# A change to a kernel

A Trainium2 kernel in raw Bass. Each change is traced through the code before it is run; then its result is given, and at the end why.

## The inputs

From the reference program:

~~~python
D_MODEL = 1024
BATCH = 1
SEQ = 1024
DEPTH = 1
DEC_BATCH = 1
DEC_SEQ = 512
PAST_LEN = 128
HEAD_DIM = 64
HEADS_PER_GROUP = 4
GROUPS = ((128, 1), (512, 4), (2048, 16))
N_GROUPS = len(GROUPS)
N_ATT_HEADS = N_GROUPS * HEADS_PER_GROUP
ATT_W = N_ATT_HEADS * HEAD_DIM
ATT_OUT = HEADS_PER_GROUP * HEAD_DIM
F_GROUPS = 6
F_CH = 128
F_W = F_GROUPS * F_CH
IN_W = 3 * ATT_W + F_W
NUM_BUCKETS = 32
MAX_DISTANCE = 1024
N_EXPERTS = 16
CAPACITY_FACTOR = 2
D_FF = 2048
N_BRANCH = 2
EPS = 1e-6
NEG = -1e30
kernel_name = "hybrid_dilated_fnet_ec_encoder"
_drawn_inputs = setup_inputs
def setup_inputs(seed: int = 0) -> dict:
    key = jax.random.key(seed)
    ks = jax.random.split(key, 16)
    f32 = jnp.float32
    def nrm(k, shape, scale):
        return jax.random.normal(k, shape, f32) * scale
    return {
        "x_prompt": nrm(ks[0], (BATCH, SEQ, D_MODEL), 1.0),
        "x_sample": nrm(ks[1], (DEC_BATCH, DEC_SEQ, D_MODEL), 1.0),
        "rel_bias": nrm(ks[2], (NUM_BUCKETS, N_ATT_HEADS), 0.5),
        "norm1_g": 1.0 + nrm(ks[3], (DEPTH, D_MODEL), 0.02),
        "w_in": nrm(ks[4], (DEPTH, D_MODEL, IN_W), D_MODEL ** -0.5),
        "w_attn_br": nrm(ks[5], (DEPTH, ATT_OUT, D_MODEL), ATT_OUT ** -0.5),
        "w_four_br": nrm(ks[6], (DEPTH, F_W, D_MODEL), F_W ** -0.5),
        "w_gate": nrm(ks[7], (DEPTH, D_MODEL, N_BRANCH * D_MODEL), D_MODEL ** -0.5),
        "b_gate": nrm(ks[8], (DEPTH, N_BRANCH * D_MODEL), 0.02),
        "w_out": nrm(ks[9], (DEPTH, D_MODEL, D_MODEL), D_MODEL ** -0.5),
        "norm2_g": 1.0 + nrm(ks[10], (DEPTH, D_MODEL), 0.02),
        "w_router": nrm(ks[11], (DEPTH, D_MODEL, N_EXPERTS), D_MODEL ** -0.5),
        "w_exp_gate": nrm(ks[12], (DEPTH, N_EXPERTS, D_MODEL, D_FF), D_MODEL ** -0.5),
        "w_exp_up": nrm(ks[13], (DEPTH, N_EXPERTS, D_MODEL, D_FF), D_MODEL ** -0.5),
        "w_exp_down": nrm(ks[14], (DEPTH, N_EXPERTS, D_FF, D_MODEL), D_FF ** -0.5),
        "final_g": 1.0 + nrm(ks[15], (D_MODEL,), 0.02),
    }
def setup_inputs(seed=0):
    import zlib
    import numpy as np
    out = dict(_drawn_inputs(seed))
    spreads = {}
    factors = {'norm1_g': 4.477, 'b_gate': 8.0, 'norm2_g': 3.521, 'final_g': 2.858}
    for name, (base, spread) in spreads.items():
        noise = np.random.default_rng([zlib.crc32(name.encode()), seed]).standard_normal(out[name].shape)
        drawn = base * np.exp(spread * noise) if base else spread * noise
        out[name] = __import__('jax').numpy.asarray(drawn.astype(out[name].dtype))
    for name, factor in factors.items():
        out[name] = (out[name] * factor).astype(out[name].dtype)
    return out
~~~

## The kernel

This version passes the check below. Parts that the changes do not touch are left out, as marked.

~~~python
from collections import namedtuple
from contextlib import ExitStack
import concourse.bass as bass
import numpy as np
from concourse import mybir
F32 = mybir.dt.float32
F32R = mybir.dt.float32r
U32 = mybir.dt.uint32
ALU = mybir.AluOpType
ACT = mybir.ActivationFunctionType
AX = mybir.AxisListType
P = 128
D = 1024
KT = D // P
SEQS = ((0, 1024), (1024, 512))
TOKENS = 1536
NT = TOKENS // P
CH = 512
NCH = TOKENS // CH
HD = 64
HEADS = 4
GROUPS = ((128, 1), (512, 4), (2048, 16))
NG = len(GROUPS)
HALF = 64
GW = HEADS * HD
ATT_W = NG * GW
F_GROUPS = 6
F_W = F_GROUPS * P
BUCKETS = 32
MAX_DISTANCE = 1024
E = 16
CAPS = tuple(2 * n // E for _, n in SEQS)
CAP = sum(CAPS)
FF = 2048
FT = FF // P
EPS = 1e-6
NEG = -1e30
WB = 256
# ... lines 39 to 42 left out
def bucket_of(rel):
    nb = BUCKETS // 2
# ... lines 45 to 48 left out
def bucket_one_hot():
    table = np.zeros((BUCKETS + 1, len(TABLES), TOEP), np.float32)
    place = np.arange(TOEP) - 191
    for i, (g, classes) in enumerate(TABLES):
        dil = GROUPS[g][1]
        seen = (place % classes == 0) & (np.abs(place) <= HALF * classes)
        row = np.where(seen, bucket_of(dil // classes * place), BUCKETS)
# ... lines 56 to 67 left out
def attention_plan(g):
    dil = GROUPS[g][1]
    tiles, values = [], []
    for s, (base, n) in enumerate(SEQS):
        length = n // dil
        if length > P:
            cuts = [0] + list(range(HALF, length, P)) + [length]
            for r in range(dil):
                first = len(values)
                for a, b in zip(cuts, cuts[1:]):
                    values.append((s, r, 1, a, b - a))
                for i in range(length // P):
                    keys = [(first + i + c, cuts[i + c + 1] - cuts[i + c]) for c in range(2)]
                    tiles.append(QueryTile(s=s, r=r, classes=1, q0=i * P, k0=cuts[i], keys=keys,
                                                 bias=cuts[i] - i * P + HALF))
        else:
            classes = P // length
            for r in range(dil // classes):
                values.append((s, r, classes, 0, P))
                tiles.append(QueryTile(s=s, r=r, classes=classes, q0=0, k0=0, keys=[(len(values) - 1, P)], bias=HALF))
    return tiles, values
# ... lines 89 to 93 left out
def encoder(nc, x, rel_bias, norm1_g, w_in, w_attn_br, w_four_br, w_gate, b_gate, w_out, norm2_g,
            w_router, w_eg, w_eu, w_ed, final_g, identity, one_hot, pos_prompt, pos_sample, chan, y):
    ctx = ExitStack()
    with ctx:
        ARENA = 17 * KB
        def at(name, kb, shape, dt=F32):
            return nc.alloc_sbuf_tensor_at(name, list(shape), dt, offset=int(ARENA + kb * KB))
        def sem(name):
            return ctx.enter_context(nc.semaphore(name))
        def sems(name, n):
            return [sem(f"{name}{i}") for i in range(n)]
# ... lines 105 to 111 stand in the diff
        junk = at("junk", 156, [P, D])
        hot = at("hot", 160, [BUCKETS + 1, len(TABLES) * TOEP])
        relx = at("relx", 167, [BUCKETS + 1, len(TABLES) * HEADS, P])
        toep_sb = at("toep_sb", 176, [P, len(TABLES) * HEADS, TOEP])
        qT = at("qT", 128, [P, 2, TOKENS])
        kT = at("kT", 140, [P, 2, TOKENS])
        V = at("V", 152, [P, MAXV, GW])
# ... lines 119 to 123 left out
        u = at("u", 128, [P, NT, WB])
        tabP = at("tabP", 140, [P, 8, 2, 512])
        tabS = at("tabS", 172, [P, 4, 2, 256])
        eo = at("eo", 180, [P, 4, 512])
        fe = at("fe", 188, [P, 2, 512])
        comb = at("comb", 192, [P, 2, NG, AROW])
# ... lines 130 to 160 stand in the diff
        fout = at("fout", 144, [P, 4, D])
        gF = at("gF", 160, [P, D])
        ident = at("ident", 202, [P, P])
        bg = at("bg", 202.5, [P, 2 * KT])
        relb = at("relb", 202.75, [BUCKETS + 1, NG * HEADS])
        wr = at("wr", 203, [P, KT, E])
        stat = at("stat", 203.5, [P, 64])
        negm = at("negm", 203.75, [P, 2, HEADS])
        gate = [at("gateP", 204, [CAPS[0], E]), at("gateS", 204.125, [CAPS[1], E])]
        idx = [at("idxP", 204.25, [CAPS[0], E], U32), at("idxS", 204.375, [CAPS[1], E], U32)]
        idx_in = [at("idx_inP", 204.5, [CAPS[0], 1], U32), at("idx_inS", 204.53125, [CAPS[1], 1], U32)]
        idx_out = [at("idx_outP", 204.5625, [CAPS[0], 1], U32), at("idx_outS", 204.59375, [CAPS[1], 1], U32)]
        ps = ctx.enter_context(nc.psum_tensor("ps", [P, 8, 512], F32))
        toep = nc.dram_tensor("toep", [P, len(TABLES) * HEADS, TOEP], F32, kind="Internal").ap()
# ... lines 175 to 198 stand in the diff
        t_masked, t_mm, t_sb, t_sbD, t_out, t_tab, t_rel = (sem(n) for n in ("t_masked", "t_mm", "t_sb", "t_sbD", "t_out", "t_tab", "t_rel"))
        CONSTS = 6
        with nc.Block() as block:
            @block.sync
            def _(sp):
# ... lines 204 to 209 left out
                sp.dma_start(bg[:, :], b_gate).then_inc(c_loaded, 16)
# ... lines 211 to 213 left out
                with sp.Fori(1, NT // 4) as i:
                    for s in range(4):
                        sp.wait_ge(n_xs, i * 4 + (s - 3))
                        sp.dma_start(xin[:, s, :], x[bass.ds(i * 4 * P + s * P, P), :]).then_inc(x_in_ld[s], 16)
# ... lines 218 to 224 left out
            def _(act):
# ... lines 226 to 233 left out
                def evict(i, s):
                    act.wait_ge(n_T, (i * 4 + s) * 2 + 1)
                    act.activation(xnT[:, 0:4, bass.ds((i * 4 + s) * P, P)], ps[:, 2 * (s % 2), :].rearrange("p (k t) -> p k t", k=4),
                                   ACT.Copy).then_inc(n_evA, 1)
# ... lines 238 to 278 left out
            def _(pe):
                pe.wait_ge(c_loaded, 16 * CONSTS)
                def body(i):
                    for s in range(4):
# ... lines 283 to 287 left out
                        for k in range(KT):
                            mm = pe.transpose(ps[:, 2 * (s % 2) + k // 4, (k % 4) * P:(k % 4 + 1) * P],
# ... lines 290 to 317 left out
        def copy_turned(copy, n, t, half, done):
            widths = [w for _, w in t.keys]
            src = ps[:, 4 + half, :].rearrange("p (h c q) -> p h c q", h=2, c=2)
# ... lines 321 to 326 left out
        with nc.Block() as block:
# ... lines 328 to 352 left out
            def _(pe):
# ... lines 354 to 362 left out
                def project(g):
                    p = 0
                    for b in range(2):
                        n = 3 * g + b
                        pe.wait_ge(w_loaded[b], 16 * (g + 1))
                        for hp in range(2):
                            for c in range(NCH):
                                bank_free(g, p)
                                for k in range(KT):
                                    mm = pe.matmul(ps[:, 6 + p % 2, :], wblk[:, b, k, hp * P:(hp + 1) * P],
# ... lines 373 to 376 left out
                    for s, r, classes, a, w in PLANS[g][1]:
                        bank_free(g, p)
                        for k in range(KT):
                            mm = pe.matmul(ps[0:w, 6 + p % 2, 0:GW], of_class(xnT[:, k, :], s, g, r, classes, a, w),
# ... lines 381 to 385 left out
                def scores(n):
# ... lines 387 to 390 left out
                    for h in range(HEADS):
                        rows = slice(64 * (h % 2), 64 * (h % 2) + 64)
                        mm = pe.matmul(bank_rows(2 * (n % 2) + h % 2, h, w),
# ... lines 394 to 398 left out
                def turn(n):
# ... lines 400 to 404 left out
                    for h in range(HEADS):
                        at_key = 0
                        for c, (_, w) in enumerate(t.keys):
                            mm = pe.transpose(ps[0:w, 4 + h // 2, ((h % 2) * 2 + c) * P:((h % 2) * 2 + c + 1) * P],
# ... lines 409 to 412 left out
                def outputs(n):
# ... lines 414 to 418 left out
                    for h in range(HEADS):
                        for c, (v, w) in enumerate(t.keys):
                            mm = pe.matmul(ps[:, 6 + n % 2, h * HD:(h + 1) * HD], pT[0:w, n % 2, h, c, :],
# ... lines 422 to 460 left out
            def _(dve):
# ... lines 462 to 481 left out
                def outputs(n):
                    dve.wait_ge(o_mm, n + 1)
                    dve.tensor_copy(orow[:, n % 3, 0:GW], ps[:, 6 + n % 2, 0:GW]).then_inc(o_ev, 1)
                for g in range(NG):
                    for hp in range(2):
                        for c in range(NCH):
                            p = 6 + hp * NCH + c
                            dve.wait_ge(p_mm, PB[g] + p + 1)
                            dve.tensor_copy(kT[:, hp, c * CH:(c + 1) * CH], ps[:, 6 + p % 2, :]).then_inc(kv_ev, 1)
                    for v, (s, r, classes, _, w) in enumerate(PLANS[g][1]):
                        p = 12 + v
                        dve.wait_ge(p_mm, PB[g] + p + 1)
                        dve.tensor_copy(V[0:w, v, :], ps[0:w, 6 + p % 2, 0:GW]).then_inc(kv_ev, 1)
# ... lines 495 to 504 left out
        f_tab, f_u, f_uev, f_e, f_eev, f_f, f_fe, f_fo = (sem(n) for n in ("f_tab", "f_u", "f_uev", "f_e", "f_eev", "f_f", "f_fe", "f_fo"))
        a_ld = sems("a_ld", 2)
        a_max, a_w, a_exp, a_at, a_T, a_ev = (sem(n) for n in ("a_max", "a_w", "a_exp", "a_at", "a_T", "a_ev"))
        items = [(c, s) for c in range(F_GROUPS) for s in range(2)]
        u_tiles = [(s, par, j) for s, (_, n) in enumerate(SEQS) for par in range(2) for j in range(n // 2 // P)]
        tabs = (tabP, tabS)
        with nc.Block() as block:
            @block.sync
            def _(sp):
                sp.dma_start(chan_sb[:, :, :], chan).then_inc(f_tab, 16)
                sp.dma_start(tabP[:, :, :, :], pos_prompt.rearrange("(t p) c k -> p t c k", p=P)).then_inc(f_tab, 16)
                sp.dma_start(tabS[:, :, :, :], pos_sample.rearrange("(t p) c k -> p t c k", p=P)).then_inc(f_tab, 16)
                for t in range(NT):
                    if t >= 2:
# ... lines 519 to 527 stand in the diff
                    pe.wait_ge(w_loaded[pair], 16 * 4)
                    for i, (s, par, j) in enumerate(u_tiles):
                        n = pair * NT + i
                        if n >= 2:
                            pe.wait_ge(f_uev, n - 1)
                        base, size = SEQS[s]
                        for k in range(KT):
                            toks = xnT[:, k, base:base + size].rearrange("p (n r) -> p r n", r=2)[:, par, j * P:(j + 1) * P]
                            mm = pe.matmul(ps[:, 4 + n % 2, 0:WB], toks, wblk[:, pair, k, :], start=k == 0, stop=k == KT - 1)
                        mm.then_inc(f_u, 1)
                def positions(i, par):
# ... lines 539 to 541 left out
                    first = (0 if s == 0 else 8) + par * nt
                    for part in range(2):
# ... lines 544 to 546 left out
                        for j in range(nt):
                            mm = pe.matmul(ps[:, part, 0:half], u[:, first + j, (c % 2) * P:(c % 2 + 1) * P],
                                           tabs[s][:, par * nt + j, part, :], start=j == 0, stop=j == nt - 1)
                        mm.then_inc(f_e, 1)
                def over_channels(i, par):
# ... lines 552 to 556 left out
                    for part in range(2):
                        mm = pe.matmul(ps[:, 2 + par, 0:half], chan_sb[:, part, :], eo[:, 2 * par + part, 0:half],
                                       start=part == 0, stop=part == 1)
                    mm.then_inc(f_f, 1)
                def merged(t):
# ... lines 562 to 564 left out
                    for h in range(2):
                        mm = pe.transpose(ps[:, 6, h * P:(h + 1) * P], attk[:, t % 2, h * P:(h + 1) * P], ident[:, :])
                    mm.then_inc(a_T, 1)
# ... lines 568 to 608 left out
            def _(dve):
                def weights(t):
# ... lines 611 to 619 left out
                    dve.tensor_tensor(cw[:, 4:16].rearrange("p (g h) -> p g h", g=NG), b[:, :, GW:GW + HEADS],
                                      cw[:, 0:4].rearrange("p (o h) -> p o h", o=1).broadcast_to([P, NG, HEADS]),
                                      ALU.subtract).then_inc(a_max, 1)
                def merge(t):
# ... lines 624 to 628 left out
                    dve.tensor_tensor(cw[:, 40:44], cw[:, 28:32], cw[:, 32:36], ALU.add).then_inc(a_w, 1)
                    dve.wait_ge(a_w, 6 * t + 3)
                    dve.tensor_tensor(cw[:, 40:44], cw[:, 40:44], cw[:, 36:40], ALU.add).then_inc(a_w, 1)
# ... lines 632 to 638 left out
                    for g in range(NG):
                        o = b[:, g, 0:GW].rearrange("p (h e) -> p h e", h=HEADS)
# ... lines 641 to 644 left out
                    dve.tensor_tensor(b[:, 0, 0:GW], b[:, 0, 0:GW], b[:, 1, 0:GW], ALU.add).then_inc(a_at, 1)
# ... lines 646 to 648 left out
                    dve.tensor_tensor(attk[:, t % 2, :], b[:, 0, 0:GW], b[:, 2, 0:GW], ALU.add).then_inc(a_at, 1)
                def butterfly(i):
# ... lines 651 to 655 left out
                    dve.tensor_tensor(fourT[:, c, base:base + half], fe[:, i % 2, 0:half], ps[:, 3, 0:half], ALU.add).then_inc(f_fo, 1)
                    dve.tensor_tensor(fourT[:, c, base + half:base + size], fe[:, i % 2, 0:half], ps[:, 3, 0:half],
                                      ALU.subtract).then_inc(f_fo, 1)
                for i in range(len(items)):
                    if i:
                        butterfly(i - 1)
                    weights(i)
# ... lines 663 to 734 stand in the diff
        r_T, r_TevA, r_TevD, r_lg, r_sm, r_exp, r_af, r_aT, r_aev = (sem(n) for n in (
            "r_T", "r_TevA", "r_TevD", "r_lg", "r_sm", "r_exp", "r_af", "r_aT", "r_aev"))
        r_top, r_idf, r_iT, r_fin = (sem(n) for n in ("r_top", "r_idf", "r_iT", "r_fin"))
        Row = namedtuple("Row", "out turn logits aff")
        PROMPT_TILES = SEQS[0][1] // P
        lasts = (PROMPT_TILES - 1, NT - 1)
        ROWS = []
        for t in range(NT + 1):
            late = t - 1 in lasts
            skip = lambda n: n in lasts or n < 0
            ROWS.append(Row(out=[t] if t < NT else [], turn=[t - 1] if t else [],
                            logits=[n for n in ((t - 2, t - 1) if late else (t - 2,)) if late or not skip(n)],
                            aff=[n for n in ((t - 3, t - 2, t - 1) if late else (t - 3,))
                                 if n >= 0 and (late or n not in (lasts[0] - 1, lasts[0]))]))
# ... lines 749 to 758 stand in the diff
        with nc.Block() as block:
            @block.sync
            def _(sp):
                sp.dma_start(g2[:, :], norm2_g.partition_broadcast(P)).then_inc(r_g2, 16)
                for t in range(2):
                    sp.dma_start(xres[:, t, :], x[t * P:(t + 1) * P, :]).then_inc(r_x[t], 16)
                for j in range(3):
                    load_unit(sp, 0, j)
                for t in range(NT):
                    rows = slice(t * P, (t + 1) * P)
                    sp.wait_ge(r_xn, t + 1)
                    sp.dma_start(resid[rows, :], xres[:, t % 2, :]).then_inc(r_st[t % 2], 16)
                    sp.dma_start(normed[rows, :], xn2[:, t % 2, :]).then_inc(r_st[t % 2], 16)
                    if t + 2 < NT:
                        sp.wait_ge(r_st[t % 2], 32 * (t // 2 + 1))
                        sp.dma_start(xres[:, t % 2, :], x[(t + 2) * P:(t + 3) * P, :]).then_inc(r_x[t % 2], 16)
                for b in range(2):
                    sp.wait_ge(r_st[b], 32 * (NT // 2))
            @block.tensor
# ... lines 778 to 794 stand in the diff
                        pe.wait_ge(r_TevA, t)
                        pe.wait_ge(r_TevD, t)
                    for k in range(KT):
                        mm = pe.transpose(ps[:, 2 + k // 4, (k % 4) * P:(k % 4 + 1) * P], xn2[:, t % 2, k * P:(k + 1) * P], ident[:, :])
                        if k % 4 == 3:
                            mm.then_inc(r_T, 1)
                def logits(t):
# ... lines 802 to 805 left out
                    for k in range(KT):
                        mm = pe.matmul(ps[:, 4, 0:E], xn2T[:, t % 2, k, :], wr[:, k, :], start=k == 0, stop=k == KT - 1)
                    mm.then_inc(r_lg, 1)
                def turn_aff(t):
# ... lines 810 to 812 left out
                    pe.transpose(ps[0:E, 5, 0:P], atok[:, t % 2, :], ident[:, :]).then_inc(r_aT, 1)
                for row in ROWS:
                    for t in row.out:
                        out(t)
                    for t in row.turn:
                        turn(t)
                    for t in row.logits:
                        logits(t)
                    for t in row.aff:
                        turn_aff(t)
                for s in range(2):
# ... lines 824 to 826 left out
                    pe.transpose(ps[0:cap, 6 + s, E:2 * E], idxf[s][:, :], ident[0:E, 0:E]).then_inc(r_iT, 1)
            @block.scalar
            def _(act):
                def norm(t):
# ... lines 831 to 833 left out
                    act.activation(junk2[:, :], xres[:, t % 2, :], ACT.Square, accum_out=stat[:, 0:1]).then_inc(r_ssq, 1)
# ... lines 835 to 853 left out
            def _(dve):
# ... lines 855 to 891 left out
                def top(s, r):
# ... lines 893 to 897 left out
                    dve.max_index(idxr[s][:, 8 * r:8 * r + 8], v, aff[s][:, :]).then_inc(r_top, 1)
                    dve.wait_ge(r_top, tops[0] + 2)
                    dve.match_replace(aff[s][:, :], v, aff[s][:, :], -1.0).then_inc(r_top, 1)
                    tops[0] += 3
                def as_float(s):
                    dve.wait_ge(r_top, tops[0])
                    dve.tensor_scalar(idxf[s][:, :], idxr[s][:, :], float(SEQS[s][0]), None, ALU.add).then_inc(r_idf, 1)
                rounds = iter(range(CAPS[0] // 8))
                for row in ROWS:
                    for t in row.out:
                        norm(t)
                    for t in row.turn:
                        turned(t)
                    for t in row.logits:
                        softmax(t)
                    for t in row.aff:
                        keep(t)
                    if PROMPT_TILES - 1 in row.aff:
                        dve.wait_ge(r_aev, PROMPT_TILES)
                    if row.out and row.out[0] >= PROMPT_TILES:
# ... lines 918 to 920 left out
                dve.wait_ge(r_aev, NT)
                for r in range(CAPS[1] // 8):
                    top(1, r)
                as_float(1)
                for s in range(2):
                    cap = CAPS[s]
                    dve.wait_ge(r_iT, s + 1)
                    dve.tensor_copy(gate[s][:, :], ps[0:cap, 6 + s, 0:E])
                    dve.tensor_copy(idx[s][:, :], ps[0:cap, 6 + s, E:2 * E]).then_inc(r_fin, 1)
                dve.wait_ge(r_fin, 2)
        SUBS = FT + 8
        AHEAD = 4
        x_idx, x_in, x_T, x_high, x_cut = (sem(n) for n in ("x_idx", "x_in", "x_T", "x_high", "x_cut"))
        w_high, w_cut, w_used = sem("w_high"), sem("w_cut"), sem("w_used")
        gu_low, gu_sum, gu_sig, gu_g, h_done, h_high, h_cut = (sem(n) for n in (
            "gu_low", "gu_sum", "gu_sig", "gu_g", "h_done", "h_high", "h_cut"))
        y_low, y_sum, y_ev, sc_idx, scat = (sem(n) for n in ("y_low", "y_sum", "y_ev", "sc_idx", "scat"))
# ... lines 938 to 944 stand in the diff
        def cut_part(w, q):
            part = w[:, q % AHEAD, :]
            return part.rearrange("p (a n) -> p a n", n=P) if q < FT else part
        with nc.Block() as block:
            @block.sync
            def _(sp):
                load_unit(sp, 0, 3)
                def late(e):
                    for j in range(4, 12):
                        sp.wait_ge(w_cut, e * SUBS + 2 * (j - 3))
                        sp.nop(nofuse=True)
                        load_unit(sp, e, j)
                with sp.Fori(0, E - 1) as e:
                    late(e)
                    for j in range(4):
                        sp.wait_ge(w_cut, e * SUBS + 2 * (j + 9))
                        sp.nop(nofuse=True)
                        load_unit(sp, e + 1, j)
                late(E - 1)
            @block.gpsimd
            def _(pool):
                def pick(dst, e, done, n):
                    for s in range(2):
                        pool.tensor_copy(dst[s][:, :], idx[s][:, bass.ds(e, 1)]).then_inc(done, 1)
                    pool.wait_ge(done, n)
                    pool.nop(nofuse=True)
                def gather(e, n):
                    pick(idx_in, e, x_idx, n)
                    for s in range(2):
                        pool.indirect_dma_start(xg[s][:, :], None, normed, bass.IndirectOffsetOnAxis(ap=idx_in[s][:, 0:1], axis=0)) \
                            .then_inc(x_in, 16)
                def scatter(e, n, before):
                    pool.wait_ge(y_ev, n * 2 + Y_PAIRS)
                    if before is not None:
                        pool.wait_ge(scat, before)
                    pick(idx_out, e, sc_idx, n * 2)
                    for s in range(2):
                        pool.indirect_dma_start(resid, bass.IndirectOffsetOnAxis(ap=idx_out[s][:, 0:1], axis=0), ytok[s][:, :], None,
                                                compute_op=ALU.add).then_inc(scat, 16)
# ... lines 984 to 991 left out
            def _(pe):
                def turn_tokens(n):
                    pe.wait_ge(x_in, (n + 1) * 32)
                    pe.wait_ge(gu_sum, n * FT + GU_PAIRS)
                    for k in range(KT):
                        at_col = (k % 2) * CAP
                        pe.transpose(ps[:, k // 2, at_col:at_col + CAPS[0]], xg[0][:, k * P:(k + 1) * P], ident[:, :])
                        mm = pe.transpose(ps[:, k // 2, at_col + CAPS[0]:at_col + CAP], xg[1][:, k * P:(k + 1) * P],
# ... lines 1000 to 1002 left out
                def gate_up(e):
                    pe.wait_ge(x_cut, (e + 1) * 2)
                    for q in range(FT):
                        pe.wait_ge(w_cut, e * SUBS + (q + 1))
                        pe.wait_ge(gu_sum, e * FT + (q + 1))
                        for part in range(2):
                            bank = 2 * (q % 2) + part
                            for k in range(KT):
# ... lines 1011 to 1013 left out
                                mm = pe.matmul(ps[:, bank, CAP:2 * CAP], wl[:, q % AHEAD, tile], xsplit[:, k, 0, :],
                                               start=False, stop=k == KT - 1)
                        mm.then_inc(w_used, 1)
                def down(e, last):
                    for i in range(8):
# ... lines 1019 to 1024 left out
                        for kk in range(4):
                            k = 4 * (i % 4) + kk
                            cols = slice(kk * CH, (kk + 1) * CH)
                            first, end = k == 0, k == FT - 1
# ... lines 1029 to 1033 left out
                            mm = pe.matmul(sample, hsplit[:, k, H_SAMPLE], wl[:, q % AHEAD, cols], start=False, stop=end)
# ... lines 1035 to 1044 left out
            def _(act):
# ... lines 1046 to 1051 left out
                def high_tokens(n):
                    for b in range(2):
                        act.wait_ge(x_T, n * 2 + (b + 1))
                        for i in range(2):
                            k = 4 * b + 2 * i
                            mm = act.activation(xsplit[:, k:k + 2, 0, :], ps[:, k // 2, 0:2 * CAP].rearrange("p (k t) -> p k t", k=2), ACT.Copy)
# ... lines 1058 to 1218 left out
~~~

## The check

Each version is built for the chip and then run in the instruction-level simulator with its race detector on. The run must end, and the outputs must be finite and agree with the reference within bounds. A version can fail by a data race, a semaphore race, a deadlock, NaN or inf, wrong values, a read of memory that it has not written, or a refusal by the build. The simulator fills memory that was never written with NaN and refuses most reads of bytes that still belong to an earlier tile. The race detector takes semaphore waits and drains, with what follows from them, as order. Queue order serves between TensorE's matmuls and transposes, except in the row-tile case below; on another engine it does not order a compute instruction's write after an earlier compute instruction's read, whatever the distance. It also counts as data races, when nothing orders them, two engines on one PSUM bank and 32-partition quadrant, reads included; two matmuls from different row tiles of one tiling mode into one bank and quadrant; and two Pool instructions in which different Q7 cores both read or both write the same 16 partitions, the cores being counted from each operand's start partition. A wait on an engine's compute instruction covers its earlier compute instructions. Most reads of SBUF or PSUM bytes last written under another tensor's name are refused, padding included.

## Change 1, to the kernel above

~~~diff
--- before.py
+++ after.py
@@ -105,7 +105,7 @@
         xnT = at("xnT", 0, [P, KT, TOKENS])
         attT = at("attT", 48, [P, GW // P, TOKENS])
         fourT = at("fourT", 60, [P, F_GROUPS, TOKENS])
-        wblk = at("wblk", 96, [P, 4, KT, WB])
+        wblk = at("wblk", 96, [P, 3, KT, WB])
         xin = at("xin", 128, [P, 4, D])
         xs = at("xs", 144, [P, 2, D])
         g1 = at("g1", 152, [P, D])
@@ -130,31 +130,40 @@
         attk = at("attk", 198.25, [P, 2, GW])
         cw = at("cw", 200.25, [P, 64])
         chan_sb = at("chan_sb", 200.5, [P, 2, P])
-        mixT = at("mixT", 128, [P, KT, TOKENS])
+        xlow = at("xlow", 0, [P, KT, TOKENS], F32R)
+        alow = at("alow", 48, [P, GW // P, TOKENS], F32R)
+        flow = at("flow", 60, [P, F_GROUPS, TOKENS], F32R)
+        graw = at("graw", 96, [P, 4, KT, P])
+        glow = at("glow", 96, [P, 4, KT, P], F32R)
+        ghigh = at("ghigh", 112, [P, 4, KT, P], F32R)
+        mix0 = at("mix0", 128, [P, KT, CH])
+        xh = at("xh", 144, [P, KT, CH], F32R)
+        ah = at("ah", 160, [P, GW // P, CH], F32R)
+        fh = at("fh", 164, [P, F_GROUPS, CH], F32R)
         sig = at("sig", 176, [P, 2, 2, CH])
         gated = at("gated", 184, [P, 2, 2, CH])
-        xres = at("xres", 48, [P, 2, D])
-        xn2 = at("xn2", 56, [P, 2, D])
-        xn2T = at("xn2T", 64, [P, 2, KT, P])
-        g2 = at("g2", 72, [P, D])
-        aff = [at("affP", 76, [E, 1024]), at("affS", 80, [E, 512])]
-        junk2 = at("junk2", 84, [P, D])
-        vals = [at("valsP", 88, [E, CAPS[0]]), at("valsS", 88.5, [E, CAPS[1]])]
-        idxr = [at("idxrP", 89, [E, CAPS[0]], U32), at("idxrS", 89.5, [E, CAPS[1]], U32)]
-        idxf = [at("idxfP", 90, [E, CAPS[0]]), at("idxfS", 90.5, [E, CAPS[1]])]
-        atok = at("atok", 91, [P, 2, E])
-        raw = at("raw", 0, [P, 4, 16, WB])
-        wh = at("wh", 64, [P, 4, 16 * P], F32R)
-        wl = at("wl", 96, [P, 4, 16 * P], F32R)
-        xsplit = at("xsplit", 128, [P, KT, 2, CAP], F32R)
-        hsplit = at("hsplit", 140, [P, FT, 2 * CAP], F32R)
-        xg = [at("xgP", 164, [CAPS[0], D]), at("xgS", 168, [CAPS[1], D])]
-        ytok = [at("ytokP", 172, [CAPS[0], D]), at("ytokS", 176, [CAPS[1], D])]
-        low = at("low", 180, [P, 2, 2, CAP])
-        gu = at("gu", 183, [P, 2, 2, CAP])
-        sg = at("sg", 186, [P, 2, CAP])
-        sgg = at("sgg", 187.5, [P, 2, CAP])
-        h = at("h", 189, [P, 4, CAP])
+        xres = at("xres", 144, [P, 2, D])
+        xn2 = at("xn2", 152, [P, 2, D])
+        xn2T = at("xn2T", 160, [P, 2, KT, P])
+        g2 = at("g2", 168, [P, D])
+        junk2 = at("junk2", 172, [P, D])
+        aff = [at("affP", 192, [E, 1024]), at("affS", 196, [E, 512])]
+        vals = [at("valsP", 198, [E, CAPS[0]]), at("valsS", 198.5, [E, CAPS[1]])]
+        idxr = [at("idxrP", 199, [E, CAPS[0]], U32), at("idxrS", 199.5, [E, CAPS[1]], U32)]
+        idxf = [at("idxfP", 200, [E, CAPS[0]]), at("idxfS", 200.5, [E, CAPS[1]])]
+        atok = at("atok", 201, [P, 2, E])
+        wh = at("wh", 0, [P, 4, 16 * P], F32R)
+        wl = at("wl", 32, [P, 4, 16 * P], F32R)
+        hsplit = at("hsplit", 64, [P, FT, 2 * CAP], F32R)
+        xg = [at("xgP", 88, [CAPS[0], D]), at("xgS", 92, [CAPS[1], D])]
+        raw = [at(f"raw{i}", kb, [P, 16, WB]) for i, kb in enumerate((96, 112, 176, 128))]
+        ytok = [at("ytokP", 144, [CAPS[0], D]), at("ytokS", 148, [CAPS[1], D])]
+        xsplit = at("xsplit", 152, [P, KT, 2, CAP], F32R)
+        low = at("low", 164, [P, 2, 2, CAP])
+        gu = at("gu", 167, [P, 2, 2, CAP])
+        sg = at("sg", 170, [P, 2, CAP])
+        sgg = at("sgg", 171.5, [P, 2, CAP])
+        h = at("h", 173, [P, 4, CAP])
         ylow = at("ylow", 192, [CAPS[1], 2, CH])
         ysum = at("ysum", 196, [CAPS[1], 2, CH])
         fin = at("fin", 128, [P, 4, D])
@@ -175,24 +184,23 @@
         attrows = nc.dram_tensor("attrows", [NG, TOKENS, AROW], F32, kind="Internal").ap()
         resid = nc.dram_tensor("resid", [TOKENS, D], F32, kind="Internal").ap()
         normed = nc.dram_tensor("normed", [TOKENS, D], F32, kind="Internal").ap()
-        w_loaded = sems("w_loaded", 4)
-        G0, R0 = 12, 24
+        w_loaded = sems("w_loaded", 3)
+        g_loaded = sems("g_loaded", 4)
+        wo_loaded = sem("wo_loaded")
         def in_block(n):
             return (n % 3) * ATT_W + (n // 3) * WB if n < 9 else 3 * ATT_W + (n - 9) * WB
         def load_in_block(sp, n):
             c = in_block(n)
             sp.dma_start(wblk[:, n % 3, :, :], w_in[0, :, c:c + WB].rearrange("(k p) n -> p k n", p=P)) \
               .then_inc(w_loaded[n % 3], 16)
-        def gate_cols(w, first, j):
-            return w[0, :, bass.ds(j * WB + first, WB)].rearrange("(k p) n -> p k n", p=P)
-        def load_gate_block(sp, b, j):
-            if b < 2:
-                sp.dma_start(wblk[:, b, :, :], gate_cols(w_gate, b * D, j)).then_inc(w_loaded[b], 16)
-            else:
-                sp.dma_start(wblk[:, 2, 0:2, :], gate_cols(w_attn_br, 0, j)).then_inc(w_loaded[2], 16)
-                sp.dma_start(wblk[:, 2, 2:8, :], gate_cols(w_four_br, 0, j)).then_inc(w_loaded[2], 16)
-        def gate_block_at(b, j):
-            return (j + 1) * 16 + 64 if b < 2 else (j + 1) * 32 + 64
+        def load_piece(sp, i, d, b):
+            slot = (3 * d + b) % 4
+            for k, end, w, row, col in ((0, 4, w_gate, 0, b * D), (4, 8, w_gate, 4 * P, b * D)) if b < 2 else \
+                                       ((0, 2, w_attn_br, 0, 0), (2, 8, w_four_br, 0, 0)):
+                src = w[0, row:row + (end - k) * P, bass.ds(i * (4 * P) + (col + d * P), P)]
+                sp.dma_start(graw[:, slot, k:end, :], src.rearrange("(k p) n -> p k n", p=P)).then_inc(g_loaded[slot], 16)
+        def w_out_at(k):
+            return fourT[:, k, 0:D] if k < F_GROUPS else attT[:, k - F_GROUPS, 0:D]
         c_loaded, x_in_ld = sem("c_loaded"), sems("x_in_ld", 4)
         n_ssq, n_var, n_std, n_rstd, n_xs = (sem(n) for n in ("n_ssq", "n_var", "n_std", "n_rstd", "n_xs"))
         n_T, n_evA, n_evD = sem("n_T"), sem("n_evA"), sem("n_evD")
@@ -519,9 +527,9 @@
                         sp.wait_ge(a_at, 3 * (t - 1))
                     sp.dma_start(comb[:, t % 2, :, :], attrows[:, t * P:(t + 1) * P, :].rearrange("g p f -> p g f")) \
                       .then_inc(a_ld[t % 2], 16)
-                for b in range(3):
-                    sp.wait_ge(f_u, NT * (b + 1))
-                    load_gate_block(sp, b, 0)
+                sp.wait_ge(f_u, 2 * NT)
+                for m in range(4):
+                    load_piece(sp, 0, m // 3, m % 3)
             @block.tensor
             def _(pe):
                 def channels(pair):
@@ -663,72 +671,143 @@
                     merge(i)
                 butterfly(len(items) - 1)
         m_mm, m_sig, m_gat, m_mix = (sem(n) for n in ("m_mm", "m_sig", "m_gat", "m_mix"))
-        SUB = 2 * NCH
+        g_high, g_cut, t_high, t_cut = (sem(n) for n in ("g_high", "g_cut", "t_high", "t_cut"))
+        QUAD = 4
+        FREE = 2
+        cuts = [(xnT, xh, xlow, k) for k in range(0, KT, 2)] + [(attT, ah, alow, 0)] + \
+               [(fourT, fh, flow, k) for k in range(0, F_GROUPS, 2)]
+        X_CUTS = KT // 2
+        def mix_of(c):
+            return mix0[:, :, :] if c == 0 else xnT[:, :, (c - 1) * CH:c * CH]
         with nc.Block() as block:
             @block.sync
             def _(sp):
-                with sp.Fori(0, KT // 2 - 1) as j:
-                    sp.wait_ge(m_mm, (j + 1) * (4 * SUB))
+                def pieces(c, i, d, before=None):
+                    n = (c * 2 + i) * QUAD + d
                     for b in range(3):
-                        load_gate_block(sp, b, j + 1)
-                sp.dma_start(wblk[:, 3, :, :], gate_cols(w_out, 3 * WB, 0)).then_inc(w_loaded[3], 16)
-                sp.wait_ge(m_mm, (KT // 2) * 4 * SUB)
-                for b in range(3):
-                    sp.dma_start(wblk[:, b, :, :], gate_cols(w_out, b * WB, 0)).then_inc(w_loaded[b], 16)
+                        if before is not None and 3 * before + b < 4:
+                            continue
+                        sp.wait_ge(m_mm, n * 4 - (4, 3, 2)[b])
+                        sp.nop(nofuse=True)
+                        load_piece(sp, i, d, b)
+                for d in range(QUAD):
+                    pieces(0, 0, d, d)
+                for d in range(QUAD):
+                    pieces(0, 1, d)
+                with sp.Fori(0, 2) as i:
+                    for d in range(QUAD):
+                        pieces(1, i, d)
+                for k in range(KT):
+                    pieces(2, k // QUAD, k % QUAD)
+                    sp.dma_start(w_out_at(k), w_out[0, k * P:(k + 1) * P, :]).then_inc(wo_loaded, 16)
             @block.tensor
             def _(pe):
-                def pair(j, first=False):
-                    for b in range(3):
-                        pe.wait_ge(w_loaded[b], gate_block_at(b, j))
-                    for dt in range(2):
-                        for c in range(NCH):
-                            s = dt * NCH + c
-                            if s >= 2 or not first:
-                                pe.wait_ge(m_gat, (j * SUB + s - 1) * 2)
-                            toks = slice(c * CH, (c + 1) * CH)
-                            cols = slice(dt * P, (dt + 1) * P)
-                            for q, (b, ks, src) in enumerate(((0, range(8), xnT), (1, range(8), xnT), (2, range(2), attT),
-                                                              (2, range(2, 8), fourT))):
-                                for k in ks:
-                                    mm = pe.matmul(ps[:, 4 * (s % 2) + q, :], wblk[:, b, k, cols], src[:, k - ks[0], toks],
-                                                   start=k == ks[0], stop=k == ks[-1])
-                                mm.then_inc(m_mm, 1)
-                pair(0, True)
-                with pe.Fori(1, KT // 2) as j:
-                    pair(j)
+                def step(c, i, d):
+                    n = (c * 2 + i) * QUAD + d
+                    cols = slice(c * CH, (c + 1) * CH)
+                    pe.wait_ge(m_gat, n * 2 + (2 * FREE - 2))
+                    for q, (b, first, tiles, high, low) in enumerate((
+                            (0, 0, KT, xh, xlow), (1, 0, KT, xh, xlow), (2, 0, 2, ah, alow), (2, 2, F_GROUPS, fh, flow))):
+                        slot = (3 * d + b) % 4
+                        if q < 3:
+                            pe.wait_ge(g_cut, n * 3 + (b + 1))
+                        if q == 2:
+                            pe.wait_ge(t_cut, (c + 1) * len(cuts))
+                        for k in range(tiles):
+                            if q == 0 and d == 0 and k % 2 == 0:
+                                pe.wait_ge(t_cut, c * len(cuts) + k // 2 + 1)
+                            bank = ps[:, 4 * (d % 2) + q, :]
+                            wk = first + k
+                            pe.matmul(bank, ghigh[:, slot, wk, :], high[:, k, :], start=k == 0, stop=False)
+                            pe.matmul(bank, ghigh[:, slot, wk, :], low[:, k, cols], start=False, stop=False)
+                            mm = pe.matmul(bank, glow[:, slot, wk, :], high[:, k, :], start=False, stop=k == tiles - 1)
+                        mm.then_inc(m_mm, 1)
+                for c in range(NCH):
+                    with pe.Fori(0, 2) as i:
+                        for d in range(QUAD):
+                            step(c, i, d)
             @block.scalar
             def _(act):
-                def pair(j, first=False):
-                    for s in range(SUB):
-                        for q in range(2):
-                            act.wait_ge(m_mm, (j * SUB + s) * 4 + q + 1)
-                            if q == 0 and (s >= 2 or not first):
-                                act.wait_ge(m_gat, (j * SUB + s - 1) * 2)
-                            act.nop(nofuse=True)
-                            act.activation(sig[:, s % 2, q, :], ps[:, 4 * (s % 2) + q, :], ACT.Sigmoid,
-                                           bias=bg[:, bass.ds(j * 2 + (q * KT + s // NCH), 1)]).then_inc(m_sig, 1)
-                pair(0, True)
-                with act.Fori(1, KT // 2) as j:
-                    pair(j)
+                def high(turn, d, b):
+                    slot = (3 * d + b) % 4
+                    act.wait_ge(g_loaded[slot], (turn * 3 + (3 * d + b) // 4 + 1) * 32)
+                    act.activation(ghigh[:, slot, :, :], graw[:, slot, :, :], ACT.Copy).then_inc(g_high, 1)
+                def cut(c, which):
+                    for src, dst, _, k in which:
+                        act.activation(dst[:, k:k + 2, :], src[:, k:k + 2, c * CH:(c + 1) * CH], ACT.Copy).then_inc(t_high, 1)
+                def quad(c, i, last=False):
+                    for d in range(QUAD):
+                        n = (c * 2 + i) * QUAD + d
+                        for b in range(3):
+                            if d + 1 < QUAD:
+                                high(c * 2 + i, d + 1, b)
+                            elif not last:
+                                high(c * 2 + i + 1, 0, b)
+                            if b < 2:
+                                act.wait_ge(m_mm, n * 4 + (b + 1))
+                                if b == 0:
+                                    act.wait_ge(m_gat, n * 2 + (2 * FREE - 2))
+                                act.nop(nofuse=True)
+                                act.activation(sig[:, d % 2, b, :], ps[:, 4 * (d % 2) + b, :], ACT.Sigmoid,
+                                               bias=bg[:, bass.ds(i * QUAD + (b * KT + d), 1)]).then_inc(m_sig, 1)
+                high(0, 0, 0)
+                cut(0, cuts[:X_CUTS])
+                high(0, 0, 1)
+                cut(0, cuts[X_CUTS:])
+                high(0, 0, 2)
+                for c in range(NCH - 1):
+                    with act.Fori(0, 2) as i:
+                        quad(c, i)
+                    act.wait_ge(m_mm, ((c + 1) * 8 - 1) * 4 + 2)
+                    cut(c + 1, cuts[:X_CUTS])
+                    act.wait_ge(m_mm, (c + 1) * 8 * 4)
+                    cut(c + 1, cuts[X_CUTS:])
+                quad(NCH - 1, 0)
+                quad(NCH - 1, 1, last=True)
             @block.vector
             def _(dve):
-                def pair(j, first=False):
-                    for s in range(SUB):
-                        n = j * SUB + s
+                dve.sem_inc(m_gat, 2 * FREE)
+                dve.sem_inc(m_mix, FREE)
+                def low(turn, d, b):
+                    slot = (3 * d + b) % 4
+                    dve.wait_ge(g_high, turn * 12 + (3 * d + b + 1))
+                    dve.tensor_tensor(glow[:, slot, :, :], graw[:, slot, :, :], ghigh[:, slot, :, :].bitcast(F32),
+                                      ALU.subtract).then_inc(g_cut, 1)
+                def cut(c, first, end):
+                    for m, (src, high, dst, k) in list(enumerate(cuts))[first:end]:
+                        cols = slice(c * CH, (c + 1) * CH)
+                        dve.wait_ge(t_high, c * len(cuts) + m + 1)
+                        dve.tensor_tensor(dst[:, k:k + 2, cols], src[:, k:k + 2, cols], high[:, k:k + 2, :].bitcast(F32),
+                                          ALU.subtract).then_inc(t_cut, 1)
+                def quad(c, i, last=False):
+                    for d in range(QUAD):
+                        n = (c * 2 + i) * QUAD + d
+                        for b in range(3):
+                            if d + 1 < QUAD:
+                                low(c * 2 + i, d + 1, b)
+                            elif not last:
+                                low(c * 2 + i + 1, 0, b)
                         for q in range(2):
-                            dve.wait_ge(m_sig, n * 2 + q + 1)
-                            dve.wait_ge(m_mm, n * 4 + q + 3)
-                            if q == 0 and (s >= 2 or not first):
-                                dve.wait_ge(m_mix, n - 1)
-                            dve.tensor_tensor(gated[:, s % 2, q, :], ps[:, 4 * (s % 2) + 2 + q, :], sig[:, s % 2, q, :],
+                            dve.wait_ge(m_sig, n * 2 + (q + 1))
+                            dve.wait_ge(m_mm, n * 4 + (q + 3))
+                            if q == 0:
+                                dve.wait_ge(m_mix, n + (FREE - 1))
+                            dve.tensor_tensor(gated[:, d % 2, q, :], ps[:, 4 * (d % 2) + 2 + q, :], sig[:, d % 2, q, :],
                                               ALU.mult).then_inc(m_gat, 1)
-                        dve.wait_ge(m_gat, n * 2 + 2)
-                        c = s % NCH
-                        dve.tensor_tensor(mixT[:, bass.ds(j * 2 + s // NCH, 1), c * CH:(c + 1) * CH].rearrange("p o t -> p (o t)"),
-                                          gated[:, s % 2, 0, :], gated[:, s % 2, 1, :], ALU.add).then_inc(m_mix, 1)
-                pair(0, True)
-                with dve.Fori(1, KT // 2) as j:
-                    pair(j)
+                        dve.wait_ge(m_gat, n * 2 + (2 + 2 * FREE))
+                        dve.tensor_tensor(mix_of(c)[:, bass.ds(i * QUAD + d, 1), :].rearrange("p o t -> p (o t)"),
+                                          gated[:, d % 2, 0, :], gated[:, d % 2, 1, :], ALU.add).then_inc(m_mix, 1)
+                low(0, 0, 0)
+                cut(0, 0, X_CUTS)
+                low(0, 0, 1)
+                cut(0, X_CUTS, len(cuts))
+                low(0, 0, 2)
+                for c in range(NCH - 1):
+                    with dve.Fori(0, 2) as i:
+                        quad(c, i)
+                    cut(c + 1, 0, len(cuts))
+                quad(NCH - 1, 0)
+                quad(NCH - 1, 1, last=True)
         raw_ld = sems("raw_ld", 4)
         r_g2, r_x, r_st = sem("r_g2"), sems("r_x", 2), sems("r_st", 2)
         r_y, r_x2, r_ssq, r_var, r_std, r_rstd, r_xn = (sem(n) for n in ("r_y", "r_x2", "r_ssq", "r_var", "r_std", "r_rstd", "r_xn"))
@@ -749,10 +828,10 @@
         def load_unit(sp, e, j):
             for i in range(2):
                 if j < 8:
-                    dst = raw[:, j % 4, 8 * i:8 * i + 8, :]
+                    dst = raw[j % 4][:, 8 * i:8 * i + 8, :]
                     src = (w_eg, w_eu)[i][0, bass.ds(e, 1), :, j * WB:(j + 1) * WB]
                 else:
-                    dst = raw[:, j % 4, 8 * i:8 * i + 8, :].rearrange("p a n -> p (a n)").rearrange("p (k n) -> p k n", k=4)
+                    dst = raw[j % 4][:, 8 * i:8 * i + 8, :].rearrange("p a n -> p (a n)").rearrange("p (k n) -> p k n", k=4)
                     row, c = (j % 2) * D + i * CH, (j - 8) // 2 * CH
                     src = w_ed[0, bass.ds(e, 1), row:row + CH, c:c + CH]
                 sp.dma_start(dst, src.rearrange("o (k p) n -> p (o k) n", p=P)).then_inc(raw_ld[j % 4], 16)
@@ -778,17 +857,14 @@
             def _(pe):
                 def out(t):
                     if t == 0:
-                        for b in range(3):
-                            pe.wait_ge(w_loaded[b], gate_block_at(b, 3) + 16)
-                        pe.wait_ge(w_loaded[3], 16)
+                        pe.wait_ge(wo_loaded, 16 * KT)
                     if t:
                         pe.wait_ge(r_x2, 2 * t)
-                    for nb in range(4):
+                    for nb in range(2):
                         for k in range(KT):
-                            mm = pe.matmul(ps[:, nb // 2, (nb % 2) * WB:(nb % 2 + 1) * WB], mixT[:, k, t * P:(t + 1) * P],
-                                           wblk[:, nb, k, :], start=k == 0, stop=k == KT - 1)
-                        if nb % 2:
-                            mm.then_inc(r_y, 1)
+                            mm = pe.matmul(ps[:, nb, :], mix_of(t // 4)[:, k, (t % 4) * P:(t % 4 + 1) * P],
+                                           w_out_at(k)[:, nb * CH:(nb + 1) * CH], start=k == 0, stop=k == KT - 1)
+                        mm.then_inc(r_y, 1)
                 def turn(t):
                     pe.wait_ge(r_xn, t + 1)
                     if t:
@@ -938,7 +1014,7 @@
         GU_PAIRS, Y_PAIRS = 2, 2
         H_LOW, H_HIGH, H_SAMPLE = slice(0, P), slice(P, 2 * P), slice(2 * P, 3 * P)
         def raw_part(q):
-            unit = raw[:, q // 2 % 4, :, :]
+            unit = raw[q // 2 % 4][:, :, :]
             if q < FT:
                 return unit[:, :, (q % 2) * P:(q % 2 + 1) * P]
             return unit[:, 8 * (q % 2):8 * (q % 2) + 8, :].rearrange("p a n -> p (a n)")
~~~

### Trace

1. The hunks in order.
 - Tensors: `wblk` shrinks to three blocks (96 to 120 KB). `mixT` goes. `xlow`, `alow` and `flow` alias `xnT`, `attT` and `fourT`. `graw`/`glow` sit at 96, `ghigh` at 112, `mix0` at 128, `xh` at 144, `ah` at 160, `fh` at 164. Router and expert buffers move, and `raw` becomes four tensors.
 - Loading: `load_piece`, `g_loaded[4]`, `wo_loaded` and `w_out_at` replace the gate blocks.
 - Fourier block, sync engine: waits `f_u` at 2·NT, then loads pieces 0 to 3.
 - Mix block: all engines rewritten, with split float32r matmuls, semaphores `g_high`, `g_cut`, `t_high`, `t_cut`, banks `4 * (d % 2) + q`, and `w_out` loaded into `fourT`/`attT`.
 - Router: `load_unit` indexes the `raw` list; `out` uses `mix_of` and `w_out_at` with two 512-column banks. Experts: `raw_part` indexes the list.

2. Space and aliasing of the mix block. `graw` is 4·8·128·4 = 16 KB (96 to 112), `ghigh` 112 to 128, `mix0` 128 to 144, `xh` 144 to 160, `ah` 4 KB to 164, `fh` 12 KB to 176, `sig` to 184, `gated` to 192. No two live ones overlap except the intended in-place pairs. The early loads in the Fourier block write 96 to 112, which is `wblk` blocks 0 and 1. `sp.wait_ge(f_u, 2 * NT)` covers pairs 0 and 1. Block 2, at 112 to 120, is not written there, so this is closed.

3. Is a `graw` slot reloaded too early? Piece m = 3n + b uses slot m % 4; its previous holder is m − 4.
 - For b = 0 that is step n−2, b = 2, whose weights also serve q = 3, finished at m_mm = 4n − 4.
 - For b = 1 it is step n−1, b = 0, finished at 4n − 3.
 - For b = 2 it is step n−1, b = 1, finished at 4n − 2.
 `sp.wait_ge(m_mm, n * 4 - (4, 3, 2)[b])` gives exactly these. At n = 1, b = 1 the value is 1; at n = 23 the values are 88, 89, 90. Slot reuse closes, and the ACT write of `ghigh` inherits it through `g_loaded`. Pieces 0 to 3 are skipped by `3 * before + b < 4`, and the ACT wait for piece 0 is (0+0+1)·32, met by two DMAs.

4. Are the pre-filled counts right? `dve.sem_inc(m_gat, 2 * FREE)` gives 4. PE waits 2n + 2: at n = 0 it needs 2; at n = 2 it needs 6, so one step gated, which is step 0, the last user of those banks. `m_mix` starts at 2; the wait n + 1 at n = 2 needs 3, so step 0 is mixed. The add waits 2n + 6, which is both products of step n. PSUM banks are therefore freed by both readers, since the gated product follows `m_sig`.

5. Can the new waits deadlock at a turn's end? At step 7, ACT runs high of piece 24 (load at m_mm 28), sigmoid 0 (29), high of piece 25 (29), sigmoid 1 (30), then high of piece 26 (30). Each needs only matmuls PE reaches with steps 5 and 6 gated. DVE's three `low` calls follow those same `g_high` values before its products. Then ACT waits 30 and cuts `xh`, and 32 before cutting `ah`/`fh`. PE's step 8 waits `t_cut` at 8 + k/2 + 1. No cycle appears.

6. Is `xh` overwritten while in use? `act.wait_ge(m_mm, ((c + 1) * 8 - 1) * 4 + 2)` is 30 for c = 0, covering q = 0 and q = 1 of step 7, the last readers of `xh`. The attention and Fourier parts wait 32. DVE's reads of the same highs precede `t_cut`, on which PE waited. This closes.

7. Does the mix write trample `xlow`? At c = 1, `mix_of` writes `xnT` columns 0 to 511 over `xlow` chunk 0. DVE first waits m_mm ≥ 8·4 + 3, which covers every matmul of chunk 0. The bytes are later read under the name `xnT`. ACT and DVE cut other columns. Closed.

8. Is the `w_out` load ordered after the reads of what it replaces? It writes `fourT[:, k, 0:D]`, columns 0 to 1023, which are chunks 0 and 1 of `flow` row k. For k = 0, `pieces(2, 0, 0)` has n = (2·2+0)·4 + 0 = 16, and its waits are 60, 61 and 62. Directly after comes `sp.dma_start(w_out_at(k), ...)`.
 Step 15 (c = 1, i = 1, d = 3) increments `m_mm` to 61 after q = 0, 62 after q = 1, 63 after q = 2 and 64 after q = 3. The q = 3 entry is `(2, 2, F_GROUPS, fh, flow)`, and it reads `low[:, k, cols]` with cols 512 to 1023 and k from 0. So `flow[:, 0, 512:1024]` is read by a matmul finishing under count 64, while the DMA overwriting those bytes needs only 62.

9. Does something else order them? The sync queue's earlier waits are lower counts. The piece DMAs issued before it are not waited upon, and `g_loaded` is waited by ACT, not by the sync engine. PE's q = 3 of step 15 waits only for cuts of step 15 and `t_cut`, not for this DMA. The sync loop `sp.Fori(0, 2)` waits on nothing from PE's later work. Attention and Fourier matmuls (24 of them) still lie ahead of count 64, so the window is real. Nothing orders the write after that read.

10. Do other rows share this? k = 1 has n = 17 and a last wait of 66, past 64, so step 15 is complete. Rows k = 2 to 5, and `attT` for k = 6 and 7, come later still. Chunk 2 columns (1024 up) are untouched by `0:D`. Only k = 0 is exposed.

11. Router and experts. `raw0`, `raw1` and `raw2` at 96, 112 and 176 are dead after the mix block, and `raw3` at 128 over `mix0` is loaded only in the expert block by `load_unit(sp, 0, 3)`. `xres` to `junk2` fill 144 to 176; `aff` onward fills 192 to about 201.1, below `ident` at 202. `out` waits `wo_loaded` at 128, eight DMAs. Each bank receives 512 columns, one full bank, so it is legal. `hsplit` is 24 KB (64 to 88), and `xg` ends at 96. These close.

12. Operand rules: the high and low tensors are float32r written by ACT and DVE, and DVE reads the highs through `bitcast(F32)`. All are SBUF with 128 partitions; nothing here calls for a refusal.

13. Weighing: the one fault is the `w_out` row 0 DMA against the last Fourier matmuls of chunk 1. A detector that takes waits as order sees it unordered on every schedule; if the DMA landed early the numbers would also change. No earlier hang or refusal was found. The forecast is a data race in SBUF on `fourT`/`flow` row 0.

Verdict before the run: it fails with a data race (chance of passing: 6 in 100).

### Result

The version failed with a data race.

~~~text
RaceCondition: Single-core race (core 0)
WRITE(fourT_51) without proper synchronization with prior op READ(flow_79) which is PE instruction #2968, but this WRITE is only synchronized with PE instructions through #2960. The current op is SDMA packets on HWDGE queue of SP (qSPDynamicHW) engines 0,1,2,3,4,5,6,7,8,9,10,11,12,13,14,15 (#187 on engine 0).
Prior Instruction I-5812 :  PE Matmult out=[dt.float32@ps_set+3584:[[4096, 128], [1, 512]]] in=[dt.float32r@flow_79_set+512:[[9216, 128], [1, 512]], dt.float32r@ghigh_82_set+3328:[[4096, 128], [1, 128]]] start_tensor_calc=False stop_tensor_calc=False tile_size=(128, 128) tile_position=(0, 0) 
Current Instruction I-4985 :  SP DMACopy out=[dt.float32@fourT_51_set:[[9216, 128], [1, 1024]]] in=[dt.float32@in_w_out_dram_set:[[1024, 128], [1, 1024]]] queue=qSPDynamicHW mode=Copy oob_is_err=True cce_op=AluOpType.bypass single_packet=False ant_dge_precooked=True  update:S[wo_loaded]+=16
~~~

## Trying a fix

Step 8 found this: the SP write to `fourT_51` meets PE #2968's read of `flow_79+512`, ordered only through #2960. Row 0 must wait for `m_mm` 64; placed after `pieces(2, 0, 0)`, this wait matches the next piece's and holds back no load.

~~~diff
--- before.py
+++ after.py
@@ -700,4 +700,5 @@
                 for k in range(KT):
                     pieces(2, k // QUAD, k % QUAD)
+                    sp.wait_ge(m_mm, (2 * 2 * QUAD + k) * 4)
                     sp.dma_start(w_out_at(k), w_out[0, k * P:(k + 1) * P, :]).then_inc(wo_loaded, 16)
             @block.tensor
~~~

For k = 0 the wait is 64, which covers all of step 15 and so every read of chunks 0 and 1. For k = 7 it is 92, below the final 96, and each wait needs only steps whose pieces are already issued, so no hang should follow. Space and counts stay as they were. The remaining risk is a fault that the race hid, in the moved router or expert buffers. Chance of passing: 85 in 100.

The patched version passed the check.

The run confirms that the wait closes the race and that nothing behind it fails the check; it was not run on a chip. The patch cures the fault but orders more than it needs: rows 1 to 7, already past 64, now wait two counts longer (row 1 for 68 instead of 66). So "holds back no load" is true of the pieces only. The printed code shows no other place to mend.

## Why change 1 failed

The rule, from the Trainium skill's architecture page, is that engines are ordered only by semaphores, and unsynchronised access to the same memory is a real hazard. A chip could therefore multiply by `w_out` data; not run.

Before the change, `w_out` went into `wblk`: blocks 0 to 2 only after `sp.wait_ge(m_mm, (KT // 2) * 4 * SUB)`, the count that the last of the mix matmuls brings, and block 3 into space that the gate loads did not use. The change reused `fourT` and `attT` behind waits that were sized for `graw` slots.

The trace in hindsight. Steps 8 and 9 decided it, with the right row, counts and matmul; the message confirms them.

Two wordings are off, and neither changes the finding. Step 5, "matmuls PE reaches with steps 5 and 6 gated", asks for more than the code does: step 7 waits `m_gat` at 16, which is 4 + 12, so steps 0 to 5 suffice and step 6 need not be gated. Step 9, "waits only for cuts of step 15 and `t_cut`", is false: the step also begins with `pe.wait_ge(m_gat, n * 2 + (2 * FREE - 2))`, 32 here; it does not order the DMA either.

Step 10 is borne out by the code: k = 1 waits to 66. The patched version's pass settles the other closed steps for the simulator only.

To carry over. When a DMA reuses a buffer behind waits written for a different buffer, check that those waits, with what follows from them, cover the last access to every byte that the DMA writes, on every trip.
